# A change to a kernel

A Trainium2 kernel in raw Bass. Each change is traced through the code before it is run; then its result is given, and at the end why.

## The inputs

From the reference program:

~~~python
D_MODEL = 1024
BATCH = 1
SEQ = 1024
DEPTH = 1
DEC_BATCH = 8
DEC_SEQ = 1
PAST_LEN = 8192
PAGE_SIZE = 128
H_MLSTM = 4
DK_MLSTM = D_MODEL // 8
DV_MLSTM = D_MODEL // 8
W_MLSTM = H_MLSTM * DV_MLSTM
H_RET = 4
DK_RET = D_MODEL // 8
DV_RET = D_MODEL // 8
W_RET = H_RET * DV_RET
MIX_WIDTH = W_MLSTM + W_RET
CHUNK = 128
ROPE_BASE = 10000.0
EPS = 1e-6
PEER_HEADS = 8
PEER_NKEYS = 128
PEER_EXPERTS = PEER_NKEYS * PEER_NKEYS
PEER_QDIM = 256
PEER_HALF = PEER_QDIM // 2
PEER_TOPK = 16
PEER_BLOCK = 128
OFF_MQ = 0
OFF_MK = OFF_MQ + H_MLSTM * DK_MLSTM
OFF_MV = OFF_MK + H_MLSTM * DK_MLSTM
OFF_MO = OFF_MV + W_MLSTM
OFF_MI = OFF_MO + W_MLSTM
OFF_MF = OFF_MI + H_MLSTM
OFF_RQ = OFF_MF + H_MLSTM
OFF_RK = OFF_RQ + H_RET * DK_RET
OFF_RV = OFF_RK + H_RET * DK_RET
OFF_RG = OFF_RV + W_RET
PROJ_WIDTH = OFF_RG + W_RET
kernel_name = 'hymba_mlstm_retention_peer_step'
_drawn_inputs = setup_inputs
def setup_inputs(seed: int = 0) -> dict:
    key = jax.random.key(seed)
    ks = jax.random.split(key, 20)
    nrm = jax.random.normal
    f32 = jnp.float32
    return {
        'x_prompt': nrm(ks[0], (BATCH, SEQ, D_MODEL), f32),
        'x_sample': nrm(ks[1], (DEC_BATCH, DEC_SEQ, D_MODEL), f32),
        'state_mlstm_C': 0.1 * nrm(ks[2], (DEPTH, DEC_BATCH, H_MLSTM, DK_MLSTM, DV_MLSTM), f32),
        'state_mlstm_n': 0.1 * nrm(ks[3], (DEPTH, DEC_BATCH, H_MLSTM, DK_MLSTM), f32),
        'state_mlstm_m': nrm(ks[4], (DEPTH, DEC_BATCH, H_MLSTM), f32),
        'state_ret_S': nrm(ks[5], (DEPTH, DEC_BATCH, H_RET, DK_RET, DV_RET), f32),
        'pos_sample': jnp.full((DEC_BATCH,), PAST_LEN, dtype=jnp.int32),
        'rms_mix_g': 1.0 + 0.02 * nrm(ks[6], (DEPTH, D_MODEL), f32),
        'w_in': nrm(ks[7], (DEPTH, D_MODEL, PROJ_WIDTH), f32) * D_MODEL ** -0.5,
        'b_igate': 0.1 * nrm(ks[8], (DEPTH, H_MLSTM), f32),
        'b_fgate': jnp.linspace(3.0, 6.0, H_MLSTM, dtype=f32)[None, :] + 0.01 * nrm(ks[9], (DEPTH, H_MLSTM), f32),
        'norm_mlstm_g': 1.0 + 0.02 * nrm(ks[10], (DEPTH, W_MLSTM), f32),
        'norm_ret_g': 1.0 + 0.02 * nrm(ks[11], (DEPTH, W_RET), f32),
        'w_out': nrm(ks[12], (DEPTH, MIX_WIDTH, D_MODEL), f32) * MIX_WIDTH ** -0.5,
        'rms_ffn_g': 1.0 + 0.02 * nrm(ks[13], (DEPTH, D_MODEL), f32),
        'w_query': nrm(ks[14], (DEPTH, D_MODEL, PEER_HEADS * PEER_QDIM), f32) * D_MODEL ** -0.5,
        'sub_keys': nrm(ks[15], (DEPTH, PEER_HEADS, 2, PEER_NKEYS, PEER_HALF), f32) * PEER_HALF ** -0.5,
        'peer_u': nrm(ks[16], (DEPTH, PEER_EXPERTS, D_MODEL), f32) * D_MODEL ** -0.5,
        'peer_v': nrm(ks[17], (DEPTH, PEER_EXPERTS, D_MODEL), f32) * PEER_HEADS ** -0.5,
        'rms_final_g': 1.0 + 0.02 * nrm(ks[18], (D_MODEL,), f32),
    }
def setup_inputs(seed=0):
    import zlib
    import numpy as np
    out = dict(_drawn_inputs(seed))
    spreads = {}
    factors = {'norm_mlstm_g': 37.76, 'norm_ret_g': 35.83, 'rms_final_g': 23.774, 'rms_ffn_g': 16.07}
    for name, (base, spread) in spreads.items():
        noise = np.random.default_rng([zlib.crc32(name.encode()), seed]).standard_normal(out[name].shape)
        drawn = base * np.exp(spread * noise) if base else spread * noise
        out[name] = __import__('jax').numpy.asarray(drawn.astype(out[name].dtype))
    for name, factor in factors.items():
        out[name] = (out[name] * factor).astype(out[name].dtype)
    return out
~~~

## The kernel

This version passes the check below. Parts that the changes do not touch are left out, as marked.

~~~python
from contextlib import ExitStack
import numpy as np
import concourse.bass as bass
from concourse import mybir
F32 = mybir.dt.float32
F32R = mybir.dt.float32r
U32 = mybir.dt.uint32
I32 = mybir.dt.int32
ALU = mybir.AluOpType
ACT = mybir.ActivationFunctionType
AX = mybir.AxisListType
P = 128
D = 1024
ND = D // P
SEQ = 1024
NC = SEQ // P
NS = 8
T = SEQ + NS
NT = NC + 1
H = 4
# ... lines 21 to 28 left out
Q0, K0, V0, ONE0, O0 = 0, P, 2 * P, 3 * P, 3 * P + 1
NEG = -1.0e30
def rows(t):
    return P if t < NC else NS
class Chain:
# ... lines 34 to 46 left out
    def link(self, ins):
        ins.then_inc(self.sem, 1)
        self.n += 1
        self.wait(self.n)
        return self.n
    def mark(self, ins):
        ins.then_inc(self.sem, 1)
        self.n += 1
        return self.n
    def wait(self, n):
        self.eng.wait_ge(self.sem, self.value(n))
UNITS = [(dk, g) for g in range(2) for dk in range(ND)] + [(0, 2)]
def transpose_units_pe(nc, pe, src, ident, bank, tr_done, tr_free, ready):
    for u, (dk, g) in enumerate(UNITS):
# ... lines 61 to 73 left out
        last.then_inc(tr_done, 1)
def transpose_units_out(nc, dve, dst, gcol, bank, tr_done, tr_free):
    for u, (dk, g) in enumerate(UNITS):
        dve.wait_ge(tr_done, u + 1)
        b = bank[u % len(bank)]
        if g < 2:
            nc.vector.tensor_scalar(dst[:, dk, 4 * g * P:(4 * g + 4) * P], b[:, :], gcol[:, dk:dk + 1], None,
                                    ALU.mult).then_inc(tr_free, 1)
        else:
            nc.vector.tensor_tensor(dst[:, :, SEQ:T], b[:, 0:ND * NS].rearrange("p (k n) -> p k n", k=ND),
                                    gcol[:, :].unsqueeze(2).broadcast_to([P, ND, NS]),
                                    ALU.mult).then_inc(tr_free, 1)
def build(nc, A, O):
    with ExitStack() as top:
        def sb(ctx, name, shape, dt=F32):
            return ctx.enter_context(nc.sbuf_tensor(name, shape, dt))
# ... lines 90 to 105 left out
        ident = sb(top, "ident", [P, P])
# ... lines 107 to 109 left out
        with ExitStack() as mixer:
            mixer_stages(nc, A, O, mixer, sb, ps, sem, clear, ident, hnT, x2_dram, x2_saved)
        with ExitStack() as routing:
            routing_stages(nc, A, routing, sb, ps, sem, ident, hnT, g_dram, g_tail)
        for group in range(2):
            if group:
                clear("x_")
            with ExitStack() as sweep:
                expert_sweep(nc, A, O, sweep, sb, ps, sem, ident, hnT, g_dram, g_tail, x2_dram, group)
def mixer_stages(nc, A, O, own, sb, ps, sem, clear, ident, hnT, x2_dram, x2_saved):
    mix = sb(own, "mix", [P, NT, D])
    xnT = hnT
# ... lines 122 to 126 left out
    with ExitStack() as st, nc.Block() as block:
# ... lines 128 to 131 left out
        bank = [ps(st, f"n_tr{i}") for i in range(4)]
        x_in = [sem(f"x_in{t}") for t in range(NT)]
        const_in, ones_set, sq_done, ms_done, root_done, rstd_done, xn_done, tr_done, tr_free = (
# ... lines 135 to 137 left out
        def _(sp):
            for t in range(NT):
                sp.dma_start(mix[:rows(t), t, :], A["x"][t * P:t * P + rows(t), :]).then_inc(x_in[t], 16)
            sp.dma_start(ident[:, :], A["ident"]).then_inc(const_in, 16)
            sp.dma_start(gain[:, :, :], A["gains"]).then_inc(const_in, 16)
        @block.scalar
        def _(act):
            act.wait_ge(ones_set, 1)
            for t in range(NT):
# ... lines 147 to 149 left out
                nc.scalar.activation(junk[:rows(t), :], mix[:rows(t), t, :], ACT.Square,
                                     accum_out=ss[:rows(t), t:t + 1]).then_inc(sq_done, 1)
# ... lines 152 to 154 left out
            for t in range(NT):
                nc.scalar.activation(xn[:rows(t), t, :], mix[:rows(t), t, :], ACT.Copy,
                                     scale=rstd[:rows(t), t:t + 1]).then_inc(xn_done, 1)
        @block.vector
        def _(dve):
            nc.vector.memset(ss[:, :], 1.0).then_inc(ones_set, 1)
            dve.wait_ge(sq_done, NT)
            nc.vector.tensor_scalar(ss[:, :], ss[:, :], 1.0 / D, EPS, ALU.mult, ALU.add).then_inc(ms_done, 1)
            dve.wait_ge(root_done, 1)
            nc.vector.reciprocal(rstd[:, :], rstd[:, :]).then_inc(rstd_done, 1)
            dve.wait_ge(const_in, 32)
            transpose_units_out(nc, dve, xnT, gmix, bank, tr_done, tr_free)
        @block.tensor
        def _(pe):
            pe.wait_ge(const_in, 32)
            transpose_units_pe(nc, pe, xn, ident, bank, tr_done, tr_free,
                               lambda g: pe.wait_ge(xn_done, (4, 8, NT)[g]))
    with ExitStack() as st, nc.Block() as block:
# ... lines 173 to 197 left out
        def _(sp):
            for dst, src in ((wif[:, :, :], A["w_if"]), (bif[:, :], A["b_if"]), (msk[:, :], A["start_mask"]),
                             (delta[:, :], A["delta4"]), (m_in[:, :], A["m_in"]), (ones4[:, :], A["ones4"])):
                sp.dma_start(dst, src).then_inc(gate_in, 16)
            sp.wait_ge(rows_done, 1)
            sp.dma_start(O["m"], mnew[:, NC - 1:NC + NS]).then_inc(m_out, 16)
            sp.wait_ge(m_out, 16)
        @block.tensor
        def _(pe):
            pe.wait_ge(gate_in, 96)
            for c in range(3):
                for g, bk in ((0, pi), (1, pf)):
                    for k in range(ND):
                        last = nc.tensor.matmul(bk[c][:H, 0:TC], wif[:, k, g * H:(g + 1) * H],
                                                xnT[:, k, c * TC:(c + 1) * TC], start=(k == 0), stop=(k == ND - 1))
            last.then_inc(pre_done, 1)
            pe.wait_ge(rows_done, 1)
            for t in range(NT):
                for q in range(4):
                    last = nc.tensor.transpose(pc[:rows(t), (t * 4 + q) * H:(t * 4 + q + 1) * H],
                                               row[:, q, t * P:t * P + rows(t)], ident[:H, :H])
# ... lines 219 to 222 left out
        def _(act):
            act.wait_ge(z_done, 1)
            nc.scalar.activation(ez[:, :], ez[:, :], ACT.Exp, scale=-1.0).then_inc(e1_done, 1)
# ... lines 226 to 228 left out
            nc.scalar.activation(cols[:, :, 1:4, :], cols[:, :, 1:4, :], ACT.Exp).then_inc(exp_out, 1)
            act.wait_ge(dec_ps, 1)
            nc.scalar.activation(dec[:, :, :], pd[:, 0:H * 2 * NC].rearrange("p (h c) -> p h c", h=H),
                                 ACT.Exp).then_inc(exp_out, 1)
        @block.vector
        def _(dve):
# ... lines 235 to 241 left out
            for c in range(3):
                s = slice(c * TC, (c + 1) * TC)
                ch.mark(v.tensor_scalar(ig[:, s], pi[c][:H, 0:TC], bif[:, 0:1], None, ALU.add))
                ch.link(v.tensor_scalar(zf[:, s], pf[c][:H, 0:TC], bif[:, 1:2], None, ALU.add))
            v.scalar_tensor_tensor(ez[:, :], zf[:, :], -1.0, zf[:, :], ALU.mult, ALU.max).then_inc(z_done, 1)
            dve.wait_ge(e2_done, 1)
            ch.link(v.scalar_tensor_tensor(lf[:, :], zf[:, :], 0.0, ez[:, :], ALU.min, ALU.subtract))
            ch.link(v.tensor_tensor_scan(b[:, :], msk[:, :], lf[:, :], 0.0, ALU.mult, ALU.add))
            ch.mark(v.tensor_tensor(row[:, 0, :], ig[:, :], b[:, :], ALU.subtract))
            bl = b[:, 0:SEQ].rearrange("p (c t) -> p c t", t=P)[:, :, P - 1]
            ch.link(v.tensor_copy(shift[:, P:SEQ].rearrange("p (c t) -> p c t", t=P)[:, :, 0], bl[:, 0:NC - 1]))
            ch.mark(v.tensor_tensor_scan(M[:, 0:SEQ], shift[:, :], row[:, 0, 0:SEQ], 0.0, ALU.add, ALU.max))
# ... lines 254 to 256 left out
            ch.mark(v.tensor_tensor(mnew[:, NC:NC + NS], M[:, SEQ:T], b[:, SEQ:T], ALU.add))
            ch.link(v.tensor_tensor(mnew[:, 0:NC], ml, bl, ALU.add))
# ... lines 259 to 261 left out
            ch.mark(v.tensor_tensor(c3(row[:, 1, :]), mprev[:, :].unsqueeze(2).broadcast_to([H, NC, P]), M3,
                                    ALU.subtract))
            ch.mark(v.tensor_tensor(row[:, 1, SEQ:T], m_in[:, :], M[:, SEQ:T], ALU.subtract))
            ch.mark(v.scalar_tensor_tensor(row[:, 2, :], M[:, :], -1.0, b[:, :], ALU.mult, ALU.subtract))
            ch.mark(v.tensor_tensor(c3(row[:, 3, :]), c3(row[:, 0, :]), ml.unsqueeze(2).broadcast_to([H, NC, P]),
                                    ALU.subtract))
            ch.link(v.tensor_tensor(row[:, 3, SEQ:T], row[:, 0, SEQ:T], M[:, SEQ:T], ALU.subtract))
            for h in range(H):
                ch.mark(v.tensor_scalar(negmd[:, h, :], M[:, 0:SEQ], delta[:, h:h + 1], -1.0, ALU.mult, ALU.mult))
                ch.mark(v.tensor_scalar(decmd[:, h, 0:NC], c3(row[:, 1, :])[:, :, P - 1], delta[:, h:h + 1], None,
                                        ALU.mult))
                last = v.tensor_scalar(decmd[:, h, NC:2 * NC], row[:, 1, SEQ:T], delta[:, h:h + 1], None, ALU.mult)
# ... lines 274 to 279 left out
    head_loop(nc, A, O, sb, ps, sem, ident, xnT, mix, cols, dec, negmd, False)
    clear("h_")
    head_loop(nc, A, O, sb, ps, sem, ident, xnT, mix, cols, dec, negmd, True)
    with ExitStack() as st, nc.Block() as block:
# ... lines 284 to 289 left out
        bank = [ps(st, f"o_tr{i}") for i in range(4)]
        py = [ps(st, f"o_y{i}") for i in range(4)]
        x_in = sem("x2_in")
        wo_in, ones_set, mt_done, mt_free, y_done, x2_done, sq_done, ms_done, root_done, rstd_done, hn_done, h_done, h_free = (
# ... lines 294 to 296 left out
        def _(sp):
            sp.dma_start(wo[:, :, :], A["w_out"]).then_inc(wo_in, 16)
            for t in range(NT):
                sp.dma_start(x2[:rows(t), t, :], A["x"][t * P:t * P + rows(t), :]).then_inc(x_in, 16)
            for t in range(NT):
                sp.wait_ge(x2_done, 2 * t + 2)
                sp.dma_start(x2_dram[t * P:t * P + rows(t), :], x2[:rows(t), t, :]).then_inc(x2_saved, 16)
            sp.wait_ge(x2_saved, 16 * NT)
        @block.tensor
        def _(pe):
            transpose_units_pe(nc, pe, mix, ident, bank, mt_done, mt_free, lambda g: None)
            pe.wait_ge(wo_in, 16)
            pe.wait_ge(mt_free, len(UNITS))
            for t in range(NT):
                for n in range(2):
# ... lines 312 to 314 left out
                    for k in range(ND):
                        last = nc.tensor.matmul(py[u % 4][:rows(t), :], mixT[:, k, t * P:t * P + rows(t)],
                                                wo[:, k, n * 512:(n + 1) * 512], start=(k == 0), stop=(k == ND - 1))
                    last.then_inc(y_done, 1)
            transpose_units_pe(nc, pe, mix, ident, bank, h_done, h_free, lambda g: pe.wait_ge(hn_done, (4, 8, NT)[g]))
        @block.scalar
        def _(act):
            act.wait_ge(ones_set, 1)
            for t in range(NT):
# ... lines 324 to 326 left out
                nc.scalar.activation(junk[:rows(t), :], x2[:rows(t), t, :], ACT.Square,
                                     accum_out=ss[:rows(t), t:t + 1]).then_inc(sq_done, 1)
# ... lines 329 to 331 left out
            for t in range(NT):
                nc.scalar.activation(mix[:rows(t), t, :], x2[:rows(t), t, :], ACT.Copy,
                                     scale=rstd[:rows(t), t:t + 1]).then_inc(hn_done, 1)
        @block.vector
        def _(dve):
# ... lines 337 to 339 left out
            for t in range(NT):
                for n in range(2):
                    u = 2 * t + n
                    s = slice(n * 512, (n + 1) * 512)
                    dve.wait_ge(y_done, u + 1)
                    nc.vector.tensor_tensor(x2[:rows(t), t, s], py[u % 4][:rows(t), :], x2[:rows(t), t, s],
                                            ALU.add).then_inc(x2_done, 1)
            dve.wait_ge(sq_done, NT)
            nc.vector.tensor_scalar(ss[:, :], ss[:, :], 1.0 / D, EPS, ALU.mult, ALU.add).then_inc(ms_done, 1)
            dve.wait_ge(root_done, 1)
            nc.vector.reciprocal(rstd[:, :], rstd[:, :]).then_inc(rstd_done, 1)
            transpose_units_out(nc, dve, hnT, gffn, bank, h_done, h_free)
def head_loop(nc, A, O, sb, ps, sem, ident, xnT, mix, cols, dec, negmd, ret):
    n0 = "r" if ret else "m"
    base = H if ret else 0
    W = P if ret else P + 1
# ... lines 356 to 362 stand in the diff
        den = sb(st, n0 + "_den", [P, 2])
        stats = sb(st, n0 + "_stats", [P, NT, 6])
        mv = sb(st, n0 + "_mv", [P, NT, 2])
        qkT = sb(st, n0 + "_qkT", [P, 2, 2 * P])
        sd = sb(st, n0 + "_sd", [P, P])
        ka = sb(st, n0 + "_ka", [P, P])
        C = sb(st, n0 + "_C", [P, H, W])
        cs = sb(st, n0 + "_cs", [P, H, NS, W])
        kbig = sb(st, n0 + "_kbig", [NS, NS, P])
        qm = sb(st, n0 + "_qm", [P, NS, P])
        dmask = sb(st, n0 + "_dmask", [NS, NS, P])
        if ret:
            rot = sb(st, "r_rot", [P, NT, 2, 2, P // 2])
            cosin = sb(st, "r_cosin", [P, 2, NT, P // 2])
            m1 = sb(st, "r_m1", [P, 2, 2, P // 2])
            m2 = sb(st, "r_m2", [P, 2, 2, P // 2])
            rcol = sb(st, "r_col", [P, 3, H])
            rdec1 = sb(st, "r_dec1", [P, H])
            pos = sb(st, "r_pos", [NS, 1], I32)
            posf = sb(st, "r_posf", [NS, 1])
            inv = sb(st, "r_inv", [NS, P // 2])
            ang = sb(st, "r_ang", [NS, 2, P // 2])
            turns = sb(st, "r_turns", [NS, 2, P // 2])
        else:
            neg = sb(st, "m_neg", [P, P])
            ones4 = sb(st, "m_ones4", [H, P])
            pb = ps(st, "m_pb", (P, 1024))
        pp = [ps(st, f"{n0}_pp{i}") for i in range(2)]
        pt, pS, pA, pU = (ps(st, f"{n0}_p{i}") for i in "tSAU")
        names = ("w_in0 w_in1 const_in preset bc_done arg_done dm_done pj_done pj_out tr_done "
# ... lines 393 to 399 stand in the diff
            if ret:
                loads += [(dm[:, :, :], A["dmat"]), (cosin[:, :, 0:NC, :], A["cosin"]), (rcol[:, :, :], A["rcol"]),
                          (rdec1[:, :], A["rdec1"]), (pos[:, :], A["pos"]), (inv[:, :], A["inv"])]
            else:
                loads += [(neg[:, :], A["neg"]), (ones4[:, :], A["ones4"])]
            for dst, src in loads:
                sp.dma_start(dst, src).then_inc(S["const_in"], 16)
            for s in range(2):
                sp.dma_start(w[:, s, :, :], A["w_heads"][base + s]).then_inc(S[f"w_in{s}"], 16)
            sp.dma_start(cs[:, :, :, :], A["cs" + n0]).then_inc(S["cs_in"], 16)
            for h in range(H):
# ... lines 411 to 420 stand in the diff
        def _(pe):
            mm, tp = nc.tensor.matmul, nc.tensor.transpose
# ... lines 423 to 436 stand in the diff
                if not ret:
                    pe.wait_ge(S["arg_done"], h * NC)
                    for i in range(2):
# ... lines 440 to 487 stand in the diff
            act.wait_ge(S["preset"], 1)
            if ret:
                act.wait_ge(S["preset"], 2)
# ... lines 491 to 516 stand in the diff
                ac(mv[:, :, 1], mv[:, :, 1], ACT.Sqrt).then_inc(S["root_done"], 1)
        @block.vector
        def _(dve):
            v = nc.vector
            ch = Chain(dve, S["chain"])
            ch.mark(v.memset(qm[:, :, :], 0.0))
            ch.mark(v.memset(stats[:, :, :], 1.0))
# ... lines 524 to 530 stand in the diff
                TP = [6.28125, 253 / 131072, 2 * np.pi - 6.28125 - 253 / 131072]
                ch.link(v.tensor_copy(posf[:, :], pos[:, :]))
                ch.link(v.tensor_scalar(ang[:, 1, :], inv[:, :], posf[:, 0:1], None, ALU.mult))
                ch.link(v.tensor_scalar(turns[:, 1, :], ang[:, 1, :], float(1 / (2 * np.pi)), 0.0, ALU.mult, ALU.add))
                ch.link(v.tensor_scalar(turns[:, 0, :], turns[:, 1, :], 0.25, 12582912.0, ALU.add, ALU.add))
                ch.link(v.tensor_scalar(turns[:, 1, :], turns[:, 1, :], 12582912.0, -12582912.0, ALU.add, ALU.add))
                ch.link(v.tensor_scalar(turns[:, 0, :], turns[:, 0, :], -12582912.0, 0.0, ALU.add, ALU.add))
                ch.link(v.tensor_copy(ang[:, 0, :], ang[:, 1, :]))
                for c in TP:
                    ch.link(v.scalar_tensor_tensor(ang[:, :, :], turns[:, :, :], -float(np.float32(c)), ang[:, :, :],
                                                   ALU.mult, ALU.add))
                ch.link(v.tensor_scalar(ang[:, 0, :], ang[:, 0, :], float(np.pi / 2), 0.0, ALU.add, ALU.add))
                v.tensor_scalar(ang[:, :, :], ang[:, :, :], 3.1415925, -3.1415925, ALU.min,
                                ALU.max).then_inc(S["preset"], 1)
                dve.wait_ge(S["preset"], 3)
            with dve.Fori(0, H) as h:
                ch.enter(h, PER["ret" if ret else "mlstm"])
                g0 = h + base
                if not ret:
                    dve.wait_ge(S["bc_done"], h + 1)
                    dve.wait_ge(S["sd_done"], h * NC)
                    for c in range(NC):
# ... lines 553 to 581 stand in the diff
                        dve.wait_ge(S["s_done"], h * NC + t + 1)
                        if not ret and t == 0:
                            dve.wait_ge(S["dm_done"], h + 1)
                        dve.wait_ge(S["a_done"], h * NC + t)
# ... lines 586 to 596 stand in the diff
                                                   ALU.add).then_inc(S["c_done"], 1)
                            ch.link(v.tensor_copy(hx[:, 0:W], pA[:, 0:W]))
                            ch.link(v.scalar_tensor_tensor(hx[:, 0:W], pA[:, 256:256 + W], winter, hx[:, 0:W],
                                                           ALU.mult, ALU.add))
                    else:
                        dve.wait_ge(S["up_done"], h * NS)
                        v.scalar_tensor_tensor(kbig[:, :, :], kk.unsqueeze(1).broadcast_to([NS, NS, P]),
                                               1.0 if ret else acol, dmask[:, :, :], ALU.mult,
# ... lines 605 to 614 stand in the diff
                        ch.link(v.tensor_scalar(den[:r, 0:1], hx[:r, P:P + 1], -1.0, cols[:r, t, 2, bass.ds(h, 1)],
                                                ALU.mult, ALU.max))
                        ch.link(v.tensor_tensor(den[:r, 0:1], den[:r, 0:1], hx[:r, P:P + 1], ALU.max))
                        ch.link(v.reciprocal(den[:r, 1:2], den[:r, 0:1]))
                        ch.link(v.tensor_scalar(hh[:r, t, :], hx[:r, 0:P], den[:r, 1:2], None, ALU.mult))
                    else:
# ... lines 621 to 645 stand in the diff
    gtT = sb(own, "gtT", [P, T])
    with ExitStack() as both:
        idx = sb(both, "idx", [P, 4, NT, 2, 2, TOPK])
        tops = sb(both, "tops", [P, 4, NT, 2, TOPK])
        posn = sb(both, "posn", [P, 4, NT, 2, TOPK], U32)
        with ExitStack() as st, nc.Block() as block:
            wq = sb(st, "wq", [P, 2, ND, 2 * P])
            sk = sb(st, "sk", [P, PH, 2, NK])
            qT = sb(st, "qT", [P, 2, 2, T])
            tv = sb(st, "tv", [P, 4, 2, TOPK])
            ti = sb(st, "ti", [P, NT, 2, 2, TOPK], U32)
            rest = sb(st, "rest", [P, 4, 2, NK])
            cand = sb(st, "cand", [P, 4, TOPK * TOPK])
            crest = sb(st, "crest", [P, 4, TOPK * TOPK])
            ts_ = sb(st, "ts", [P, NT, 2, TOPK])
            tp_ = sb(st, "tp", [P, NT, 2, TOPK], U32)
# ... lines 662 to 669 left out
            def _(sp):
# ... lines 671 to 673 left out
                for pr in range(3):
                    for s in range(2):
                        sp.wait_ge(q_done, 12 * pr + 6 * s + 6)
                        sp.dma_start(wq[:, s, :, :], A["w_query"][2 * pr + 2 + s]).then_inc(wq_in[s], 16)
            @block.tensor
            def _(pe):
                pe.wait_ge(sk_in, 16)
                with pe.Fori(0, 4) as pr:
                    for s in range(2):
                        pe.wait_ge(wq_in[s], 16 * pr + 16)
                        for side in range(2):
                            for c in range(3):
                                n = 6 * s + 3 * side + c
                                pe.wait_ge(q_out, 12 * pr + max(n - 2, 0))
# ... lines 688 to 692 left out
                        pe.wait_ge(q_out, 12 * pr + 6 * s + 6)
                        for gi, g in enumerate(GROUPS):
                            u = 3 * s + gi
                            if gi < 2:
                                pe.wait_ge(score_used, pr * 6 + max(u - 1, 0))
                            for q, t in enumerate(g):
                                for side in range(2):
                                    if gi == 1 and q == len(g) - 1 and side == 1:
                                        pe.wait_ge(score_used, pr * 6 + u)
                                    last = nc.tensor.matmul(pscore[u % 2][:rows(t), q, side, :],
                                                            qT[:, s, side, t * P:t * P + rows(t)],
                                                            sk[:, 2 * pr + s, side, :], start=True, stop=True)
                            last.then_inc(score_done, 1)
            @block.scalar
            def _(act):
                with act.Fori(0, 4) as pr:
                    for s in range(2):
                        for side in range(2):
                            for c in range(3):
                                n = 6 * s + 3 * side + c
                                act.wait_ge(q_done, 12 * pr + n + 1)
                                if side == 0 and c == 0:
                                    act.wait_ge(score_done, pr * 6)
                                nc.scalar.activation(qT[:, s, side, c * TC:(c + 1) * TC], pq[c][:, 0:TC],
                                                     ACT.Copy).then_inc(q_out, 1)
            @block.vector
            def _(dve):
                v = nc.vector
                ch = Chain(dve, chain)
                def tick():
                    ch.wait(ch.n)
# ... lines 724 to 729 left out
                with dve.Fori(0, 4) as pr:
                    ch.enter(pr, PER["select"])
                    for s in range(2):
                        for gi, g in enumerate(GROUPS):
                            u, r, t0, G = 3 * s + gi, rows(g[0]), g[0], len(g)
                            both_sides = [(q, side) for q in range(G) for side in range(2)]
                            sc = pscore[u % 2]
                            dve.wait_ge(score_done, pr * 6 + u + 1)
# ... lines 738 to 749 left out
                            dve.wait_ge(score_used, pr * 6 + u + 1)
# ... lines 751 to 753 left out
                            ch.wait(ch.n)
                            ch.mark(v.tensor_tensor(
                                cand[:r, 0:G, :].rearrange("p q (a b) -> p q a b", b=TOPK),
                                tv[:r, 0:G, 0, :].unsqueeze(3).broadcast_to([r, G, TOPK, TOPK]),
                                tv[:r, 0:G, 1, :].unsqueeze(2).broadcast_to([r, G, TOPK, TOPK]), ALU.add))
# ... lines 759 to 774 left out
                    ch.wait(ch.n)
                    F = NT * 2 * TOPK
                    ch.mark(v.tensor_copy(idx[:, pr].rearrange("p t s i k -> p (t s i k)"),
                                          ti[:, :, :, :, :].rearrange("p t s i k -> p (t s i k)")))
                    ch.mark(v.tensor_copy(tops[:, pr].rearrange("p t s k -> p (t s k)"),
                                          ts_[:, :, :, :].rearrange("p t s k -> p (t s k)")))
                    ch.link(v.tensor_copy(posn[:, pr].rearrange("p t s k -> p (t s k)"),
                                          tp_[:, :, :, :].rearrange("p t s k -> p (t s k)")))
                    ch.leave(4)
        with ExitStack() as st, nc.Block() as block:
# ... lines 785 to 794 left out
            pt = [ps(st, f"d_t{i}") for i in range(2)]
# ... lines 796 to 805 left out
            def _(pe):
                def body(t, r):
                    pe.wait_ge(e_done, t + 1)
                    pe.wait_ge(t_out, t)
                    for q in range(3):
                        last = nc.tensor.transpose(pt[0][:, q * P:q * P + r], e[:r, q, :], ident[:r, :r])
# ... lines 812 to 814 left out
            def _(act):
                def body(t, r):
                    act.wait_ge(diff_done, t + 1)
                    nc.scalar.activation(se[:r, :, :], se[:r, :, :], ACT.Exp).then_inc(exp_done, 1)
                    act.wait_ge(t_done, t + 1)
                    for q, dst in enumerate((e1T, e2T, gtT)):
                        last = nc.scalar.activation(dst[:, bass.ds(t * P, r)], pt[0][:, q * P:q * P + r], ACT.Copy)
# ... lines 822 to 824 left out
            def _(dve):
# ... lines 826 to 828 left out
                def body(t, r):
# ... lines 830 to 834 left out
                    for a in range(4):
                        last = v.tensor_tensor(se[:r, 2 * a:2 * a + 2, :], tops[:r, a, t, :, :],
                                               tops[:r, a, t, :, 0:1].broadcast_to([r, 2, TOPK]), ALU.subtract)
# ... lines 838 to 841 left out
                    for side in range(2):
                        ch.link(v.tensor_tensor(oh[:r, :, :], ab[:r, side, :].unsqueeze(2).broadcast_to([r, K8, TOPK]),
                                                zero16[:r, :].unsqueeze(1).broadcast_to([r, K8, TOPK]), ALU.is_equal))
                        oh4 = oh[:r, :, :].rearrange("p (h k) j -> p h k j", k=TOPK)
                        ch.link(v.tensor_tensor(oh4, oh4, i1[:r, :, side, :].unsqueeze(2).broadcast_to(
                            [r, PH, TOPK, TOPK]), ALU.mult))
                        ch.link(v.tensor_reduce(e[:r, side, :], oh[:r, :, :], AX.X, ALU.add))
# ... lines 849 to 851 left out
                    v.tensor_tensor(e[:r, 2, :].rearrange("p (h k) -> p h k", k=TOPK), se[:r, :, :],
                                    sm[:r, :, 1:2].broadcast_to([r, PH, TOPK]), ALU.mult).then_inc(e_done, 1)
# ... lines 854 to 859 left out
    with ExitStack() as st, nc.Block() as block:
# ... lines 861 to 879 left out
        def _(dve):
            v = nc.vector
            dve.wait_ge(cst, 16)
            def step(i):
                for k in range(STEP):
# ... lines 885 to 887 left out
                    v.tensor_scalar(one2[:, k, :], iota[:, :], e2T[:, tok], gtT[:, tok], ALU.is_equal,
                                    ALU.mult).then_inc(hot_done, 1)
# ... lines 890 to 893 left out
        def _(pe):
            pe.sem_inc(slot_free, STEP)
# ... lines 896 to 907 left out
        def _(act):
            def out(i, b, dst):
                act.wait_ge(slot_free, STEP * i + STEP + HALF * (b + 1))
                nc.scalar.activation(dst, pg[b][:, :].rearrange("p (t i) -> p i t", t=HALF),
                                     ACT.Copy).then_inc(bank_out, 1)
# ... lines 913 to 920 left out
def expert_sweep(nc, A, O, own, sb, ps, sem, ident, hnT, g_dram, g_tail, x2_dram, group):
    n0 = f"x{group}_"
# ... lines 923 to 930 left out
    with ExitStack() as st, nc.Block() as block:
# ... lines 932 to 971 left out
        def _(pe):
            mm = nc.tensor.matmul
            def up(g, e):
# ... lines 975 to 983 left out
                last.then_inc(a_done, 1)
# ... lines 985 to 1009 left out
        def _(act):
# ... lines 1011 to 1017 left out
            def body(g, s, first, last):
                passes = loads_of(g, s)
                for e in range(2):
                    n = 2 * g + e
                    act.wait_ge(a_done, n + 1)
# ... lines 1023 to 1037 left out
        def _(dve):
# ... lines 1039 to 1048 left out
            def add(g, blocks):
                for b in blocks:
# ... lines 1051 to 1054 left out
                    v.tensor_tensor(a3, a3, pv[b % NV][:, :, 0:C], ALU.add).then_inc(acc_done, 1)
# ... lines 1056 to 1087 left out
    with ExitStack() as st, nc.Block() as block:
# ... lines 1089 to 1093 left out
        pt = [ps(st, f"{n0}pt{i}") for i in range(4)]
        x_in = sem("x_e_xin")
        g_in2, ones_set, tr_done, x_done, sq_done, ms_done, root_done, rstd_done, xs_done, y_done, y_out = (
            sem("x_e_" + n) for n in ("g", "ones", "tr", "x", "sq", "ms", "root", "rstd", "xs", "y", "out"))
        @block.sync
        def _(sp):
            sp.dma_start(gf[:, :], A["g_final"]).then_inc(g_in2, 16)
            for t in TL:
                sp.dma_start(x2[:rows(t), t, :], x2_dram[t * P:t * P + rows(t), :]).then_inc(x_in, 16)
            for i, t in enumerate(TL):
                sp.wait_ge(y_done, i + 1)
                sp.dma_start(O["y"][t * P:t * P + rows(t), :], x2[:rows(t), t, :]).then_inc(y_out, 16)
            sp.wait_ge(y_out, 16 * len(TL))
        @block.tensor
        def _(pe):
            for i, t in enumerate(TL):
                for n in range(2):
# ... lines 1111 to 1116 left out
                    last.then_inc(tr_done, 1)
        @block.scalar
        def _(act):
            act.wait_ge(ones_set, 1)
            for i, t in enumerate(TL):
# ... lines 1122 to 1124 left out
                nc.scalar.activation(junk[:rows(t), :], x2[:rows(t), t, :], ACT.Square,
                                     accum_out=ss[:rows(t), t:t + 1]).then_inc(sq_done, 1)
# ... lines 1127 to 1129 left out
        def _(dve):
            nc.vector.memset(ss[:, :], 1.0).then_inc(ones_set, 1)
            dve.wait_ge(x_in, 16 * len(TL))
            for i, t in enumerate(TL):
                for n in range(2):
                    u = 2 * i + n
                    s = slice(n * 512, (n + 1) * 512)
                    dve.wait_ge(tr_done, u + 1)
                    nc.vector.tensor_tensor(x2[:rows(t), t, s], pt[u % 4][:rows(t), :], x2[:rows(t), t, s],
                                            ALU.add).then_inc(x_done, 1)
            dve.wait_ge(sq_done, len(TL))
            nc.vector.tensor_scalar(ss[:, :], ss[:, :], 1.0 / D, EPS, ALU.mult, ALU.add).then_inc(ms_done, 1)
            dve.wait_ge(root_done, 1)
            nc.vector.reciprocal(rstd[:, :], rstd[:, :]).then_inc(rstd_done, 1)
            dve.wait_ge(rstd_done, 1)
            dve.wait_ge(g_in2, 16)
            for i, t in enumerate(TL):
                nc.vector.scalar_tensor_tensor(x2[:rows(t), t, :], x2[:rows(t), t, :], rstd[:rows(t), t:t + 1],
                                               gf[:rows(t), :], ALU.mult, ALU.mult).then_inc(y_done, 1)
def loads_of(g, s):
    return g // 2 + 1
def constants():
# ... lines 1152 to 1159 left out
    cosin = np.stack([np.cos(ang), np.sin(ang)]).reshape(2, NC, P, P // 2).transpose(2, 0, 1, 3)
# ... lines 1161 to 1208 left out
OUTPUTS = {"y": (T, D), "cm": (H, P, P + 1), "csm": (H, P, NS, P + 1), "m": (H, 1 + NS), "cr": (H, P, P), "csr": (H, P, NS, P)}
def kernel(**inputs):
# ... lines 1211 to 1217 left out
    O = {k: nc.dram_tensor(f"out_{k}", s, F32, kind="ExternalOutput").ap() for k, s in OUTPUTS.items()}
# ... lines 1219 to 1225 left out
~~~

## The check

Each version is built for the chip and then run in the instruction-level simulator with its race detector on. The run must end, and the outputs must be finite and agree with the reference within bounds. A version can fail by a data race, a semaphore race, a deadlock, NaN or inf, wrong values, a read of memory that it has not written, or a refusal by the build. The simulator fills memory that was never written with NaN and refuses most reads of bytes that still belong to an earlier tile.

## Change 1, to the kernel above

~~~diff
--- before.py
+++ after.py
@@ -356,7 +356,7 @@
     with ExitStack() as st, nc.Block() as block:
         w = sb(st, n0 + "_w", [P, 2, ND, 512])
         pr = sb(st, n0 + "_pr", [P, NT, PROJ])
-        gate = sb(st, n0 + "_gate", [P, NT, P])
+        gate = sb(st, n0 + "_gate", [P, 2, NT, P])
         dm = sb(st, n0 + "_dm", [P, H if ret else 1, SEQ if not ret else P])
         hh = sb(st, n0 + "_h", [P, NT, P])
         hx = sb(st, n0 + "_hx", [P, P + 1])
@@ -393,7 +393,7 @@
                  "tr_out rot_done s_done sd_done ka_done a_done h_done u_done c_done kb_done "
                  "up_done cs_done hs_done heads_done root_done out_c out_cs chain cs_in var_done").split()
         S = {n: sem("h_" + n) for n in names}
-        TOK = [t for t in range(NT)]
+        TOK = [0, 1, 2, 3, NC, 4, 5, 6, 7]
         @block.sync
         def _(sp):
             loads = [(dmask[:, :, :], A["dmask"])]
@@ -411,10 +411,10 @@
                 if h < 2:
                     sp.wait_ge(S["pj_done"], NT * (h + 1))
                     sp.dma_start(w[:, h % 2, :, :], A["w_heads"][base + h + 2]).then_inc(S[f"w_in{h % 2}"], 16)
+                sp.wait_ge(S["cs_done"], NS * (h + 1))
+                sp.dma_start(O["cs" + n0][h], cs[:, h, :, :]).then_inc(S["out_cs"], 16)
                 sp.wait_ge(S["c_done"], NC * (h + 1))
                 sp.dma_start(O["c" + n0][h], C[:, h, :]).then_inc(S["out_c"], 16)
-                sp.wait_ge(S["cs_done"], NS * (h + 1))
-                sp.dma_start(O["cs" + n0][h], cs[:, h, :, :]).then_inc(S["out_cs"], 16)
             sp.wait_ge(S["out_c"], 16 * H)
             sp.wait_ge(S["out_cs"], 16 * H)
         @block.tensor
@@ -423,14 +423,20 @@
             pe.wait_ge(S["const_in"], 16 * (7 if ret else 3))
             with pe.Fori(0, H) as h:
                 hb = h % 2
-                def project(t, part):
+                def project(i, part):
+                    if i >= NT:
+                        return
+                    t = TOK[i]
                     if part == 0:
-                        if t == 0:
+                        if i == 0:
                             pe.wait_ge(S["w_in0"], ((h + 2) // 2) * 16)
                             pe.wait_ge(S["w_in1"], ((h + 1) // 2) * 16)
+                        if i >= 2:
+                            pe.wait_ge(S["pj_out"], h * NT + i - 1)
+                        elif i == 0:
                             pe.wait_ge(S["pj_out"], h * NT)
                     for k in range(4 * part, 4 * part + 4):
-                        last = mm(pp[t % 2][:rows(t), :], xnT[:, k, t * P:t * P + rows(t)], w[:, hb, k, :],
+                        last = mm(pp[i % 2][:rows(t), :], xnT[:, k, t * P:t * P + rows(t)], w[:, hb, k, :],
                                   start=(k == 0), stop=(k == ND - 1))
                     if part == 1:
                         last.then_inc(S["pj_done"], 1)
@@ -440,48 +446,50 @@
                         last = mm(pb[:, i * 512:(i + 1) * 512], ones4[:, :], negmd[:, h, i * 512:(i + 1) * 512],
                                   start=True, stop=True)
                     last.then_inc(S["bc_done"], 1)
-                project(0, 0)
-                project(0, 1)
-                for t in TOK:
-                    r = rows(t)
-                    pe.wait_ge(S["rot_done"] if ret else S["pj_out"], h * NT + t + 1)
-                    pe.wait_ge(S["tr_out"], h * NT + t)
-                    for i in range(2 if t < NC else 1):
-                        src = rot[:, t, i, :, :].rearrange("p a b -> p (a b)") if ret else pr[:, t, i * P:(i + 1) * P]
-                        last = tp(pt[:, i * P:(i + 1) * P], src, ident[:, :])
+                for i in range(2):
+                    for part in range(2):
+                        project(i, part)
+                for i, t in enumerate(TOK):
+                    if ret:
+                        pe.wait_ge(S["rot_done"], 2 * (h * NT + i + 1))
+                    else:
+                        pe.wait_ge(S["pj_out"], h * NT + i + 1)
+                    pe.wait_ge(S["tr_out"], h * NT + i)
+                    for q in range(2 if t < NC else 1):
+                        src = rot[:, t, q, :, :].rearrange("p a b -> p (a b)") if ret else pr[:, t, q * P:(q + 1) * P]
+                        last = tp(pt[:, q * P:(q + 1) * P], src, ident[:, :])
                     last.then_inc(S["tr_done"], 1)
-                    if t + 1 < NT:
-                        project(t + 1, 0)
-                    pe.wait_ge(S["tr_out"], h * NT + t + 1)
+                    project(i + 2, 0)
+                    pe.wait_ge(S["tr_out"], h * NT + i + 1)
                     if t < NC:
                         pe.wait_ge(S["sd_done"], h * NC + t)
                         mm(pS[:, 0:P], qkT[:, t % 2, P:2 * P], qkT[:, t % 2, 0:P], start=True,
                            stop=True).then_inc(S["s_done"], 1)
                         pe.wait_ge(S["ka_done"], h * NC + t + 1)
                         pe.wait_ge(S["c_done"], h * NC + t)
+                        pe.wait_ge(S["cs_done"], h * NS + (NS if i > TOK.index(NC) else 0))
                         mm(pU[:, 0:W], ka[:, :], pr[:, t, V0:V0 + W], start=True, stop=True).then_inc(S["u_done"], 1)
-                    if t + 1 < NT:
-                        project(t + 1, 1)
-                    if t < NC:
+                        project(i + 2, 1)
                         pe.wait_ge(S["sd_done"], h * NC + t + 1)
-                        pe.wait_ge(S["h_done"], h * NT + t)
+                        pe.wait_ge(S["h_done"], h * NT + i)
                         last = mm(pA[:, 0:W], sd[:, :], pr[:, t, V0:V0 + W], start=True, stop=True)
                         if t:
                             last = mm(pA[:, 256:256 + W], qkT[:, t % 2, 0:P], C[:, h, :], start=True, stop=True)
                         last.then_inc(S["a_done"], 1)
-                for n in range(NS):
-                    if n == 0:
+                    else:
                         pe.wait_ge(S["kb_done"], h + 1)
-                    pe.wait_ge(S["cs_done"], h * NS + n)
-                    if n == 0:
-                        pe.wait_ge(S["c_done"], h * NC + NC)
-                    mm(pU[:, 0:W], kbig[:, n, :], pr[:NS, NC, V0:V0 + W], start=True,
-                       stop=True).then_inc(S["up_done"], 1)
-                pe.wait_ge(S["cs_done"], h * NS + NS)
-                pe.wait_ge(S["h_done"], h * NT + NC)
-                for n in range(NS):
-                    last = mm(pA[:, 0:W], qm[:, n, :], cs[:, h, n, :], start=(n == 0), stop=(n == NS - 1))
-                last.then_inc(S["hs_done"], 1)
+                        pe.wait_ge(S["c_done"], h * NC + TOK.index(NC))
+                        for n in range(NS):
+                            u = n % 2 * 256
+                            pe.wait_ge(S["cs_done"], h * NS + max(n - 1, 0))
+                            mm(pU[:, u:u + W], kbig[:, n, :], pr[:NS, NC, V0:V0 + W], start=True,
+                               stop=True).then_inc(S["up_done"], 1)
+                        project(i + 2, 1)
+                        pe.wait_ge(S["cs_done"], h * NS + NS)
+                        pe.wait_ge(S["h_done"], h * NT + i)
+                        for n in range(NS):
+                            last = mm(pA[:, 0:W], qm[:, n, :], cs[:, h, n, :], start=(n == 0), stop=(n == NS - 1))
+                        last.then_inc(S["hs_done"], 1)
         @block.scalar
         def _(act):
             ac = nc.scalar.activation
@@ -491,26 +499,24 @@
                 ac(cosin[:NS, 1, NC, :], ang[:, 1, :], ACT.Sin)
                 ac(cosin[:NS, 0, NC, :], ang[:, 0, :], ACT.Sin).then_inc(S["preset"], 1)
             with act.Fori(0, H) as h:
-                act.wait_ge(S["heads_done"], h)
-                for t in TOK:
+                act.wait_ge(S["heads_done"], h + 1)
+                act.wait_ge(S["hs_done"], h)
+                for i, t in enumerate(TOK):
                     r = rows(t)
-                    act.wait_ge(S["pj_done"], h * NT + t + 1)
-                    ac(gate[:r, t, :], pp[t % 2][:r, 3 * P:4 * P], ACT.Exp, scale=-1.0)
-                    if ret:
-                        ac(pr[:r, t, O0:O0 + P], pp[t % 2][:r, 3 * P:4 * P], ACT.Copy)
-                    ac(pr[:r, t, 0:3 * P], pp[t % 2][:r, 0:3 * P], ACT.Copy).then_inc(S["pj_out"], 1)
+                    act.wait_ge(S["pj_done"], h * NT + i + 1)
+                    ac(gate[:r, h % 2, t, :], pp[i % 2][:r, 3 * P:4 * P], ACT.Silu if ret else ACT.Sigmoid)
+                    ac(pr[:r, t, 0:3 * P], pp[i % 2][:r, 0:3 * P], ACT.Copy).then_inc(S["pj_out"], 1)
                     if t == 0 and not ret:
                         act.wait_ge(S["arg_done"], h * NC + NC)
                         ac(dm[:, 0, :], dm[:, 0, :], ACT.Exp).then_inc(S["dm_done"], 1)
-                    act.wait_ge(S["tr_done"], h * NT + t + 1)
+                    act.wait_ge(S["tr_done"], h * NT + i + 1)
                     if t == 0:
                         act.wait_ge(S["a_done"], h * NC)
                     elif t >= 2:
-                        act.wait_ge(S["a_done"], h * NC + t - 1)
+                        act.wait_ge(S["a_done"], h * NC + (t - 1 if t < NC else 0))
                     if t < NC:
                         ac(qkT[:, t % 2, :], pt[:, 0:2 * P], ACT.Copy).then_inc(S["tr_out"], 1)
                     else:
-                        act.wait_ge(S["hs_done"], h)
                         ac(qm[:, :, :].rearrange("p a b -> p (a b)")[:, 0:NS * P:P + 1], pt[:, 0:NS],
                            ACT.Copy).then_inc(S["tr_out"], 1)
                 act.wait_ge(S["var_done"], h + 1)
@@ -524,7 +530,8 @@
             if ret:
                 ch.mark(v.memset(rot[:, NC], 1.0))
             ch.mark(v.memset(hh[:, :, :], 0.0))
-            ch.mark(v.memset(gate[:, :, :], 1.0))
+            ch.mark(v.memset(gate[:, :, :, :], 1.0))
+            dve.sem_inc(S["heads_done"], 2)
             v.memset(pr[:, :, :], 1.0).then_inc(S["preset"], 1)
             dve.wait_ge(S["const_in"], 16 * (7 if ret else 3))
             if ret:
@@ -553,29 +560,32 @@
                         v.scalar_tensor_tensor(dm[:, 0, c * P:(c + 1) * P], pb[:, c * P:(c + 1) * P],
                                                cols[:, c, 0, bass.ds(h, 1)], neg[:, :], ALU.add,
                                                ALU.min).then_inc(S["arg_done"], 1)
-                for t in TOK:
+                def rotate(i):
+                    t = TOK[i]
+                    r = rows(t)
+                    dve.wait_ge(S["pj_out"], h * NT + i + 1)
+                    cos = cosin[:r, 0, t, :].unsqueeze(1).broadcast_to([r, 4, P // 2])
+                    sin = cosin[:r, 1, t, :].unsqueeze(1).broadcast_to([r, 4, P // 2])
+                    qk4 = pr[:r, t, 0:2 * P].rearrange("p (i b) -> p i b", i=4)
+                    ch.mark(v.tensor_tensor(m1[:r].rearrange("p i a b -> p (i a) b"), qk4, cos, ALU.mult))
+                    ch.link(v.tensor_tensor(m2[:r].rearrange("p i a b -> p (i a) b"), qk4, sin, ALU.mult))
+                    v.tensor_tensor(rot[:r, t, :, 0, :], m1[:r, :, 0, :], m2[:r, :, 1, :],
+                                    ALU.subtract).then_inc(S["rot_done"], 1)
+                    v.tensor_tensor(rot[:r, t, :, 1, :], m2[:r, :, 0, :], m1[:r, :, 1, :],
+                                    ALU.add).then_inc(S["rot_done"], 1)
+                if ret:
+                    rotate(0)
+                for i, t in enumerate(TOK):
                     r = rows(t)
                     if ret:
                         winter, acol, dcol = rcol[:, 0, bass.ds(h, 1)], rcol[:, 1, bass.ds(h, 1)], rcol[:, 2, bass.ds(h, 1)]
+                        kk = rot[:r, t, 1, :, :].rearrange("p a b -> p (a b)")
+                        dve.wait_ge(S["rot_done"], 2 * (h * NT + i + 1))
                     else:
                         winter, acol = cols[:r, t, 1, bass.ds(h, 1)], cols[:r, t, 3, bass.ds(h, 1)]
                         dcol = dec[:, h, t:t + 1] if t < NC else None
-                    dve.wait_ge(S["pj_out"], h * NT + t + 1)
-                    if ret:
-                        qk = pr[:r, t, 0:2 * P].rearrange("p (i a b) -> p i a b", i=2, a=2)
-                        cos = cosin[:r, 0, t, :].unsqueeze(1).broadcast_to([r, 4, P // 2])
-                        sin = cosin[:r, 1, t, :].unsqueeze(1).broadcast_to([r, 4, P // 2])
-                        qk4 = pr[:r, t, 0:2 * P].rearrange("p (i b) -> p i b", i=4)
-                        ch.mark(v.tensor_tensor(m1[:r].rearrange("p i a b -> p (i a) b"), qk4, cos, ALU.mult))
-                        ch.link(v.tensor_tensor(m2[:r].rearrange("p i a b -> p (i a) b"), qk4, sin, ALU.mult))
-                        ch.mark(v.tensor_tensor(rot[:r, t, :, 0, :], m1[:r, :, 0, :], m2[:r, :, 1, :], ALU.subtract))
-                        v.tensor_tensor(rot[:r, t, :, 1, :], m2[:r, :, 0, :], m1[:r, :, 1, :],
-                                        ALU.add).then_inc(S["rot_done"], 1)
-                        dve.wait_ge(S["rot_done"], h * NT + t + 1)
-                        ch.wait(ch.n)
-                        kk = rot[:r, t, 1, :, :].rearrange("p a b -> p (a b)")
-                    else:
                         kk = pr[:r, t, K0:K0 + P]
+                        dve.wait_ge(S["pj_out"], h * NT + i + 1)
                     if t < NC:
                         dve.wait_ge(S["u_done"], h * NC + t)
                         v.tensor_scalar(ka[:, :], kk, acol, SCALE, ALU.mult, ALU.mult).then_inc(S["ka_done"], 1)
@@ -586,11 +596,15 @@
                         dmt = dm[:, h, :] if ret else dm[:, 0, t * P:(t + 1) * P]
                         v.scalar_tensor_tensor(sd[:, :], pS[:, 0:P], SCALE, dmt, ALU.mult,
                                                ALU.mult).then_inc(S["sd_done"], 1)
+                        if t and ret and i + 1 < NT:
+                            rotate(i + 1)
                         dve.wait_ge(S["a_done"], h * NC + t + 1)
                         dve.wait_ge(S["u_done"], h * NC + t + 1)
                         if t == 0:
                             v.tensor_copy(C[:, h, :], pU[:, 0:W]).then_inc(S["c_done"], 1)
                             ch.link(v.tensor_copy(hx[:, 0:W], pA[:, 0:W]))
+                            if ret:
+                                rotate(1)
                         else:
                             dve.wait_ge(S["c_done"], h * NC + t)
                             v.scalar_tensor_tensor(C[:, h, :], C[:, h, :], dcol, pU[:, 0:W], ALU.mult,
@@ -605,10 +619,13 @@
                                                ALU.mult).then_inc(S["kb_done"], 1)
                         dve.wait_ge(S["cs_in"], 16)
                         for n in range(NS):
+                            u = n % 2 * 256
                             dn = rdec1[:, bass.ds(h, 1)] if ret else dec[:, h, NC + n:NC + n + 1]
                             dve.wait_ge(S["up_done"], h * NS + n + 1)
-                            v.scalar_tensor_tensor(cs[:, h, n, :], cs[:, h, n, :], dn, pU[:, 0:W], ALU.mult,
+                            v.scalar_tensor_tensor(cs[:, h, n, :], cs[:, h, n, :], dn, pU[:, u:u + W], ALU.mult,
                                                    ALU.add).then_inc(S["cs_done"], 1)
+                        if ret:
+                            rotate(i + 1)
                         dve.wait_ge(S["hs_done"], h + 1)
                         ch.link(v.tensor_copy(hx[:r, 0:W], pA[:r, 0:W]))
                     if not ret:
@@ -621,25 +638,22 @@
                         ch.link(v.tensor_copy(hh[:r, t, :], hx[:r, 0:P]))
                     v.bn_stats(stats[:r, t, :], hh[:r, t, :]).then_inc(S["h_done"], 1)
                 dve.wait_ge(S["h_done"], h * NT + NT)
-                ch.mark(v.tensor_scalar(gate[:, :, :], gate[:, :, :], 1.0, None, ALU.add))
+                ch.wait(ch.n)
                 for t in TOK:
                     ch.mark(v.bn_aggr(mv[:, t, :], stats[:, t, :]))
                 ch.wait(ch.n)
                 v.tensor_scalar(mv[:, :, 1], mv[:, :, 1], EPS, None, ALU.add).then_inc(S["var_done"], 1)
-                ch.link(v.reciprocal(gate[:, :, :], gate[:, :, :]))
-                if ret:
-                    ch.link(v.tensor_tensor(gate[:, :, :], gate[:, :, :], pr[:, :, O0:O0 + P], ALU.mult))
                 dve.wait_ge(S["root_done"], h + 1)
                 ch.link(v.reciprocal(mv[:, :, 1], mv[:, :, 1]))
                 for t in TOK:
                     ch.mark(v.tensor_scalar(hh[:, t, :], hh[:, t, :], mv[:, t, 0:1], mv[:, t, 1:2], ALU.subtract,
                                             ALU.mult))
                 ch.wait(ch.n)
-                v.tensor_tensor(mix[:, :, bass.ds(g0 * P, P)], hh[:, :, :], gate[:, :, :],
+                v.tensor_tensor(mix[:, :, bass.ds(g0 * P, P)], hh[:, :, :], gate[:, h % 2, :, :],
                                 ALU.mult).then_inc(S["heads_done"], 1)
-                dve.wait_ge(S["heads_done"], h + 1)
+                dve.wait_ge(S["heads_done"], h + 3)
                 ch.leave(H)
-PER = {"mlstm": 73, "ret": 74, "select": 315, "decode": 13}
+PER = {"mlstm": 71, "ret": 62, "select": 315, "decode": 13}
 def routing_stages(nc, A, own, sb, ps, sem, ident, hnT, g_dram, g_tail):
     e1T = sb(own, "e1T", [P, T])
     e2T = sb(own, "e2T", [P, T])
~~~

### Trace

1. The hunks, in order.
- `gate` grows to `[P, 2, NT, P]`.
- `TOK` becomes `[0,1,2,3,8,4,5,6,7]`.
- The sync queue stores `cs` before `C`.
- PE `project` is indexed by position `i`, uses `pp[i % 2]` and runs two positions ahead.
- The decode item (t=8) moves to position 4, and its update matmuls alternate between `pU` columns 0 and 256.
- ACT writes `gate[h % 2]` with Silu or Sigmoid, drops the `O0` copy, and waits `heads_done` at h+1.
- DVE gets `sem_inc(heads_done, 2)`.
- `rotate` runs ahead, with two `rot_done` increments per call.
- `cs` updates read `pU[:, u:u + W]`.
- The gate arithmetic is removed, and `PER` becomes 71 and 62.

2. Does `PER` match the chain? For mlstm, hx gives 1+7*2+1=16, den and hh give 4*9=36, `bn_aggr` gives 9, the reciprocal 1, and hh scaling 9. The sum is 71. For retention, hx gives 16, hh copies 9, rotate 2*9=18, then 9+1+9=19. The sum is 62. Both constants agree.

3. Is each position rotated once? `rotate(0)` precedes the loop and t=0 calls `rotate(1)`. Positions 1, 2, 3 call 2, 3, 4; position 4 calls 5; positions 5, 6, 7 call 6, 7, 8. Position 8 is stopped by `i + 1 < NT`. `rotate(i+1)` overwrites `m1` and `m2` only after `dve.wait_ge(S["rot_done"], 2 * (h * NT + i + 1))`, which follows both readers in `rotate(i)`. The PE waits for the same even count, so both halves of `rot` are written.

4. Can the lookahead block? At position 1 DVE needs `pj_out` 3 for `rotate(2)`. PE issued `project(2, 1)` at position 0, before its `sd_done` wait. ACT reaches position 2 after `tr_out` 2, which needs only the transpose of position 1 and, for t=1, no `a_done` wait. At position 4, `rotate(5)` needs `project(5)`, issued at position 3. At position 7, `rotate(8)` needs `project(8)`, issued at position 6. No cycle appears.

5. `pp` reuse: index 2 waits `pj_out` h*9+1, index 8 waits h*9+7. Index 0 waits h*9, and index 1 follows it on the same queue. Each wait covers the previous reader of that bank.

6. `gate` and `pr` across heads: `heads_done` holds 2 after the preset. For h=2 ACT waits 3, so head 0's `mix` write is complete before `gate[0]` is rewritten. For h=1 it waits 2 and may write `gate[1]` while DVE reads `gate[0]`. `pr` has one copy. Is it still being read? ACT ended the previous head with `act.wait_ge(S["var_done"], h + 1)`, after DVE waited all nine `h_done`; the last one followed `a_done` and `u_done` of t=7. The `pr` readers are therefore finished. The DVE wait at h+3 fits 2+h+1. ACT also waits `preset`, so the early sequencer increment exposes no memset. This closes.

7. `qkT` and `qm`: t=4 at position 5 waits `a_done` h*8+3, covering t=2, the earlier user of slot 0. The t=8 item writes only `qm`, and `hs_done` h was waited at head start. `sd` and `pS` use counts by t, whose order among prompt tokens is unchanged. `pA` waits `h_done` h*9+i, matching positions.

8. `C` and `cs`: t=4 waits `c_done` h*8+4 before the update and thus before reading `C`. The store order on the sync queue waits for each tensor's own count. `w` for head 2 is requested after `pj_done` 9 and is not behind an impossible wait.

9. The `pU` bytes at position 4. PE first waits `c_done` h*8+4, so the t=3 read is over. W is 129 or 128, so the slots cover columns 0:129 and 256:385, both below 512. n=0 and n=1 wait `cs_done` h*8+0, n=2 waits h*8+1, n=7 waits h*8+6. n=2 reuses slot 0 after n=0 was read. By bytes there is no overlap. After the item, t=4 waits `cs_done` h*8+8.

10. What of the bank? 385 fp32 columns are 1540 bytes, so with `pU` starting its bank both slots lie in one 2 KiB bank, and the matmul output spans all 128 partitions. n=0 increments `up_done`; DVE passes `dve.wait_ge(S["up_done"], h * NS + n + 1)` and reads `pU[:, 0:W]`. For n=1 PE waits only `pe.wait_ge(S["cs_done"], h * NS + max(n - 1, 0))`, which is `cs_done` h*8 and already true. Its matmul writes `pU[:, 256:256 + W]` while DVE may be reading columns 0:W. The same holds for n=2 against DVE's read of n=1, through n=7 against n=6.

11. Does any other line separate that pair? The old code waited `cs_done` h*8+n before update n; the new wait is one read short for bank ownership. `kb_done` and `c_done` precede the loop. Nothing else sits between the matmuls. The Trainium skill's PSUM page states that a TensorE write and a VectorE read in one bank and quadrant collide even at disjoint columns, and that the guard has to be by bank. The suspicion stands. The older two-part `pA` use differs: DVE reads it only after both matmuls, under `a_done`.

12. Space: growth is 9*128*4=4608 bytes. The visible retention tensors sum to about 206,600 bytes of about 212,800 with `negmd` taken as [4, 4, 1024], `PROJ` as 513 and `xnT` as 33,024. `g_tail` is declared in left out lines, so the total cannot be closed; nothing printed exceeds the limit.

13. Operands: Sigmoid and Silu are ScalarE functions reading PSUM, and Silu equals the removed x times sigmoid product. Rows 8:128 of `gate[:, :, 8]` are covered by the memset of the full four-dimensional tile. The `rotate` operands are SBUF tensors on VectorE. These are legal and finite.

14. Weighing: counts, values and byte ownership hold. The one fault met is the pair of n=1 matmul write and n=0 DVE read in `pU`'s bank, first reachable in head 0 of the mlstm loop and open on every head. The forecast is a PSUM bank conflict; the doubt is whether the check counts disjoint columns of one bank as a conflict.

Verdict before the run: it fails with a data race (chance of passing: 39 in 100).

### Result

The version failed with a data race.

~~~text
PsumBankConflict: PSUM bank conflict (core 0): DVE READ(m_pU) and the earlier PE WRITE(m_pU) both use PSUM bank 7, partitions 0-31, and nothing orders them: the earlier instruction is PE instruction #237 and engine DVE is only synchronized with PE instructions through #236.
Prior Instruction I-705 :  PE Matmult wait:S[h_cs_done]>=R[PE_tmp_472] out=[dt.float32@m_pU_set+256:[[512, 128], [1, 129]]] in=[dt.float32@m_pr_set+4416:[[4680, 8], [1, 129]], dt.float32@m_kbig_set+128:[[1024, 8], [1, 128]]] start_tensor_calc=True stop_tensor_calc=True tile_size=(32, 128) tile_position=(0, 0)  update:S[h_up_done]++1
Current Instruction I-1380 : DVE TensorScalarPtr out=[dt.float32@m_cs_set:R[DVE_tmp_1378][[4128, 128], [1, 129]]] in=[dt.float32@m_cs_set:R[DVE_tmp_1378][[4128, 128], [1, 129]], dt.float32@dec_set:R[DVE_tmp_1385][[64, 128], [1, 1]], dt.float32@m_pU_set:[[512, 128], [1, 129]]] op0=AluOpType.mult reverse0=False op1=AluOpType.add reverse1=False apply_transpose=False is_tensor_scalar_addr=False is_scalar_tensor_tensor=True is_tensor_tensor_scan=False negate_second_output=False  update:S[h_cs_done]++1
~~~

## Trying a fix

Step 10 found it. The message's PE write is the n=1 matmul at `m_pU_set+256`; its DVE read is the n=0 `cs` update from `m_pU` offset 0, both in bank 7. DVE is synchronized only through PE #236, while #237 needs no read-completion wait.

~~~diff
--- before.py
+++ after.py
@@ -481,7 +481,7 @@
                         pe.wait_ge(S["c_done"], h * NC + TOK.index(NC))
                         for n in range(NS):
-                            u = n % 2 * 256
+                            slot = (pU, pS)[n % 2]
                             pe.wait_ge(S["cs_done"], h * NS + max(n - 1, 0))
-                            mm(pU[:, u:u + W], kbig[:, n, :], pr[:NS, NC, V0:V0 + W], start=True,
+                            mm(slot[:, 0:W], kbig[:, n, :], pr[:NS, NC, V0:V0 + W], start=True,
                                stop=True).then_inc(S["up_done"], 1)
                         project(i + 2, 1)
@@ -620,8 +620,8 @@
                         dve.wait_ge(S["cs_in"], 16)
                         for n in range(NS):
-                            u = n % 2 * 256
+                            slot = (pU, pS)[n % 2]
                             dn = rdec1[:, bass.ds(h, 1)] if ret else dec[:, h, NC + n:NC + n + 1]
                             dve.wait_ge(S["up_done"], h * NS + n + 1)
-                            v.scalar_tensor_tensor(cs[:, h, n, :], cs[:, h, n, :], dn, pU[:, u:u + W], ALU.mult,
+                            v.scalar_tensor_tensor(cs[:, h, n, :], cs[:, h, n, :], dn, slot[:, 0:W], ALU.mult,
                                                    ALU.add).then_inc(S["cs_done"], 1)
                         if ret:
~~~

Adjacent decode updates now use separate banks, and `cs_done` covers each slot's reuse two updates later. `pS` is idle: PE passed `sd_done` for t=3 before decode, and waits for all eight `cs_done` increments before t=4 writes it. No allocation or chain count changes, and the lookahead remains. The main risk is a later fault hidden in the moved retention rotations or the new activations, which the first run did not reach. Chance of passing: 82 in 100.

The patched version passed the check.

The pass confirms that separate banks cure the conflict; the patched version was not run on a chip. The one-update lookahead stays, with no wait added and nothing given up. That `pU` and `pS` lie in separate banks rests on the helper `ps`, whose lines are left out. The message's row of 512 fp32 elements for `m_pU` is one whole 2 KiB bank, and `pS` comes from the same call of `ps`. The forecast's "the new activations, which the first run did not reach" is false for Sigmoid: PE waited `pj_out`, which follows it, before the decode item. Silu and the retention rotations were first reached here.

## Why change 1 failed

The deciding rule comes from the Trainium skill's PSUM page and the message: two engines may not use one bank and quadrant at once, even at disjoint columns. Before the change, PE waited `cs_done` at `h * NS + n` ahead of update n, so the previous read of `pU` had finished. The page reports an error and wrong data on trn2 where such accesses overlap in time, so a chip can be harmed too (this kernel was not run there).

The trace in hindsight. Step 10 decided it, with the bank rule in step 11.

The chain counts 71 and 62, the 1540 bytes and the `cs_done` values recount correctly.

Step 12 is wrong in one input: "`PROJ` as 513". The message's `m_pr_set` row of 4680 elements is 9 * 520, and the offset 4416 is 8 * 520 + 256. The correction adds 252 bytes, giving about 206,800, still below about 212,800. The `negmd` shape there agrees with the printed line that fills `negmd[:, h, :]` from `M[:, 0:SEQ]` for each of the four heads. The patched version adds no tensor and was built, so the space suffices.

The doubt in step 14 is settled: the checker counts disjoint columns of one bank as a conflict. The trace named no second fault, and the pass of the patched version showed none.

To carry over. When one PSUM tensor is split into two column slots so that a matmul may run one update ahead of a VectorE read, check that the slots lie in different banks, unless the matmul and the read touch different 32-partition quadrants. A wait that protects the bytes of each slot need not protect the bank.
